# A change to a kernel

A Trainium2 kernel in raw Bass. Each change is traced through the code before it is run; then its result is given, and at the end why.

## The inputs

From the reference program:

~~~python
D_MODEL = 1024
BATCH = 1
SEQ = 512
DEPTH = 2
GRID_W = 64
CTX_LEN = 256
N_MIXERS = 2
N_ATTN_LAYERS = (DEPTH + 1) // 2
N_GLA_LAYERS = DEPTH // 2
ALPHA = (2.0 * DEPTH) ** 0.25
BETA = (8.0 * DEPTH) ** -0.25
LN_EPS = 1e-5
DIFF_HEADS = 8
DIFF_HEAD_DIM = D_MODEL // DIFF_HEADS // 2
Q_BLOCK = 128
ROPE_BASE = 10000.0
ROT_FREQS = DIFF_HEAD_DIM // 4
GLA_HEADS = 4
GLA_DK = D_MODEL // 2 // GLA_HEADS
GLA_DV = D_MODEL // GLA_HEADS
GLA_GATE_RANK = 16
GLA_TAU = 16.0
GLA_CHUNK = 64
N_EXPERTS = 16
N_GROUPS = 4
EXPERTS_PER_GROUP = N_EXPERTS // N_GROUPS
TOP_K = 2
D_EXPERT = D_MODEL // 2
MOE_BLOCK = 128
kernel_name = 'hybrid_diffattn_gla_grouped_moe_prefix'
_drawn_inputs = setup_inputs
def setup_inputs(seed: int = 0) -> dict:
    key = jax.random.key(seed)
    ks = jax.random.split(key, 24)
    def nrm(k, shape, scale):
        return jax.random.normal(k, shape, jnp.float32) * scale
    dk_tot = GLA_HEADS * GLA_DK
    dv_tot = GLA_HEADS * GLA_DV
    return {
        'x': nrm(ks[0], (BATCH, SEQ, D_MODEL), 1.0),
        'c': nrm(ks[1], (BATCH, D_MODEL), 1.0),
        'ctx': nrm(ks[2], (BATCH, CTX_LEN, D_MODEL), 1.0),
        'c_ctx': nrm(ks[3], (D_MODEL,), 1.0),
        'ada_w': nrm(ks[4], (DEPTH, D_MODEL, 6 * D_MODEL), D_MODEL ** -0.5),
        'ada_b': nrm(ks[5], (DEPTH, 6 * D_MODEL), 0.02),
        'ln_g': 1.0 + nrm(ks[6], (DEPTH, 2, D_MODEL), 0.02),
        'ln_b': nrm(ks[7], (DEPTH, 2, D_MODEL), 0.02),
        'attn_w_qkv': nrm(ks[8], (N_ATTN_LAYERS, D_MODEL, 3 * D_MODEL), D_MODEL ** -0.5),
        'attn_w_o': nrm(ks[9], (N_ATTN_LAYERS, D_MODEL, D_MODEL), BETA * D_MODEL ** -0.5),
        'attn_lambda': nrm(ks[10], (N_ATTN_LAYERS, 4, DIFF_HEAD_DIM), 0.1),
        'attn_subln_g': 1.0 + nrm(ks[11], (N_ATTN_LAYERS, 2 * DIFF_HEAD_DIM), 0.02),
        'gla_w_in': nrm(ks[12], (N_GLA_LAYERS, D_MODEL, 2 * dk_tot + 2 * dv_tot), D_MODEL ** -0.5),
        'gla_wg_down': nrm(ks[13], (N_GLA_LAYERS, 2, D_MODEL, GLA_GATE_RANK), D_MODEL ** -0.5),
        'gla_wg_up': nrm(ks[14], (N_GLA_LAYERS, 2, GLA_GATE_RANK, dk_tot), GLA_GATE_RANK ** -0.5),
        'gla_bg': nrm(ks[15], (N_GLA_LAYERS, 2, dk_tot), 0.1),
        'gla_norm_g': 1.0 + nrm(ks[16], (N_GLA_LAYERS, GLA_DV), 0.02),
        'gla_w_o': nrm(ks[17], (N_GLA_LAYERS, dv_tot, D_MODEL), BETA * dv_tot ** -0.5),
        'router_w': nrm(ks[18], (D_MODEL, N_EXPERTS), D_MODEL ** -0.5),
        'router_b': nrm(ks[19], (N_EXPERTS,), 0.01),
        'moe_w_gate': nrm(ks[20], (DEPTH, N_EXPERTS, D_MODEL, D_EXPERT), D_MODEL ** -0.5),
        'moe_w_up': nrm(ks[21], (DEPTH, N_EXPERTS, D_MODEL, D_EXPERT), D_MODEL ** -0.5),
        'moe_w_down': nrm(ks[22], (DEPTH, N_EXPERTS, D_EXPERT, D_MODEL), BETA * D_EXPERT ** -0.5),
    }
def setup_inputs(seed=0):
    import zlib
    import numpy as np
    out = dict(_drawn_inputs(seed))
    spreads = {}
    factors = {'attn_subln_g': 4.037, 'gla_bg': 2.956, 'gla_norm_g': 5.367}
    for name, (base, spread) in spreads.items():
        noise = np.random.default_rng([zlib.crc32(name.encode()), seed]).standard_normal(out[name].shape)
        drawn = base * np.exp(spread * noise) if base else spread * noise
        out[name] = jnp.asarray(drawn.astype(out[name].dtype))
    for name, factor in factors.items():
        out[name] = (out[name] * factor).astype(out[name].dtype)
    return out
~~~

## The kernel

This version passes the check below. Parts that the changes do not touch are left out, as marked.

~~~python
from contextlib import ExitStack
import math
import numpy as np
import concourse.bass as bass
from concourse import mybir
ALU = mybir.AluOpType
ACT = mybir.ActivationFunctionType
F32 = mybir.dt.float32
I32 = mybir.dt.int32
AX = mybir.AxisListType
P = 128
D = 1024
KC = D // P
SEQ, CTX = 512, 256
TOK = SEQ + CTX
LT, CT = SEQ // P, CTX // P
NT = LT + CT
ALPHA = 4.0 ** 0.25
EPS = 1e-5
HEADS, HD = 8, 64
# ... lines 21 to 29 left out
TILES = [NT, LT]
HB = P // 2
NTHR = TOK // HB
POS = NE // 2
RANK_AT = [0, 2, 5, 6, 9, 10, 13, 14, 1, 15, 12, 11, 8, 7, 4, 3]
MAXP = [31, 23]
PADB = MAXP[0] + 3
ROWC = 128
STREAM = [("ada", 0, j) for j in range(4)]
# ... lines 39 to 45 left out
GLA0 = len(STREAM)
# ... lines 47 to 76 left out
LAYER0_COUNTS = {
# ... lines 78 to 89 left out
    "y_all": 1,
    "scat": 192,
# ... lines 92 to 104 stand in the diff
    "lgk": 64,
    "ya_ld0": 64,
# ... lines 107 to 109 left out
def after(l, name, v):
    return v + (LAYER0_COUNTS[name] if l else 0)
def constants():
    ident = np.eye(P, dtype=np.float32)
# ... lines 114 to 129 left out
    cs = np.stack([np.cos(ang), np.sin(ang)], 1).astype(np.float32).reshape(P, 2 * SEQ)
# ... lines 131 to 135 left out
    row = np.zeros((P, ROWC), np.float32)
# ... lines 137 to 144 left out
def build(nc, a, out, consts, dumps=None):
    dumps = dumps or {}
    stack = ExitStack()
    with stack:
        def sb(name, cols, dt=F32, parts=P):
            return stack.enter_context(nc.sbuf_tensor(name, [parts, cols], dt))
        def sem(name):
            return stack.enter_context(nc.semaphore(name))
        def dram(name, shape, dt=F32):
            return nc.dram_tensor(name, shape, dt, kind="Internal").ap()
        ring = sb("ring", RING * SLOT)
        A0, A1, A2, A3 = (sb(f"arena{i}", NT * D) for i in range(4))
# ... lines 157 to 163 stand in the diff
        rowc = cst[:, 4 * P:4 * P + ROWC]
        thr, key0, rank_at, half0, jrow = (rowc[:, 0:NTHR], rowc[:, 12:28], rowc[:, 28:44], rowc[:, 44:60],
                                           rowc[:, 60:60 + MAXP[0]])
        modd = dram("mod_rows", [2, 2, 6 * D])
        pad = dram("expert_rows", [PADB * P, D])
        xsave = dram("x_between_layers", [SEQ, D])
        cur = [0]
        def take(n):
            cur[0] += n
            return sm[:, cur[0] - n:cur[0]]
        c_raw, c_act = take(16), take(16)
        modc = [take(32) for _ in range(2)]
# ... lines 176 to 179 left out
        bst, mv, sd, nmu = take(12), take(2), take(2), take(2)
        W2 = take(12)
# ... lines 182 to 187 stand in the diff
        tabI = idx32[:, 12:135]
        peI, ldI, finI = tabI[:, 0:62], tabI[:, 62:118], tabI[:, 118:123]
# ... lines 190 to 199 left out
        modc_ld = sem("mod_cols_loaded")
        xt_mm = sem("x_transposed")
        ht_l = sem("h_latent_ready")
        ht_c = sem("h_context_ready")
        S = {}
        for n in ("proj_mm", "qraw", "rot_mm", "rope_cos", "rope_done", "ctx_ev", "v_mm", "v_ev",
                  "sc_mm", "sc_half", "maxed", "exped", "pmix", "at_mm", "at_ev_lo", "at_ev_hi", "o_mm", "o_ev",
                  "lam_ld", "lam_a", "lam_b", "rms_sqrt", "dve", "act", "pool",
                  "cs_ld", "xres_ld", "routerw_ld",
# ... lines 209 to 222 stand in the diff
        X = [A2[:, :].rearrange("p (t n) -> p t n", t=NT), A1[:, :].rearrange("p (t n) -> p t n", t=NT)]
        qT = A2[:, 0:4 * TOK].rearrange("p (h t) -> p h t", h=4)
        kT = A2[:, 4 * TOK:8 * TOK].rearrange("p (h t) -> p h t", h=4)
        vA = A3[:, 0:NT * 512].rearrange("p (t n) -> p t n", t=NT)
        PR = [A3[:, NT * 512 + i * 2 * TOK:NT * 512 + (i + 1) * 2 * TOK].rearrange("p (m k) -> p m k", m=2) for i in range(2)]
# ... lines 228 to 233 left out
        ADAT = [[A3[:, 1024:1536]], [half1[:, 0, :], half1[:, 1, :]], [A0[:, 4096 + i * 512:4608 + i * 512] for i in range(3)]]
        ADAB = [[A3[:, 1536:2048]], [half1[:, 2, :], half1[:, 3, :]], [A0[:, 2048 + i * 512:2560 + i * 512] for i in range(3)]]
# ... lines 236 to 242 stand in the diff
        RT = A0[:, 2048:4096]
        xrow = A0[:, 0:D]
        xT = A0[:, D:2 * D].rearrange("p (c t) -> p c t", c=KC)
        gsil, gate = A0[:, 2 * D:2 * D + FE], A0[:, 2 * D + FE:3 * D]
        gT = A0[:, 3 * D:3 * D + FE].rearrange("p (c t) -> p c t", c=4)
        ysb = A0[:, 4 * D:5 * D]
# ... lines 249 to 255 stand in the diff
        R1 = A2[:, 0:LT * D].rearrange("p (t n) -> p t n", t=LT)
        QK = A3[:, 0:4096].rearrange("p (h k t) -> p h k t", h=GH, k=2)
        KX = A3[:, 4096:5120].rearrange("p (h t) -> p h t", h=GH)
# ... lines 259 to 262 left out
        LS = W0[:, 1536:3072].rearrange("p (d t) -> p d t", d=2)
# ... lines 264 to 266 left out
        VARO = A0[:, 1536:2048].rearrange("p (k t) -> p k t", k=4)
        VARD = [A0[:, 2048 + 768 * i:2816 + 768 * i].rearrange("p (k t) -> p k t", k=6) for i in range(2)]
        KXG = A0[:, 3584:4096].rearrange("p (d t) -> p d t", d=2)
# ... lines 270 to 275 left out
        def bcast_row(ap_1d, n):
            return ap_1d.unsqueeze(0).to_broadcast([P, n])
# ... lines 278 to 297 left out
        def expert_stream(eng, l, stream, passed):
            with eng.Fori(1, POS) as m:
                o = 28 * stream - 4
                e = eng.value_load(ldI[0:1, bass.ds(4 * m + o, 1)], min_val=2, max_val=NE - 1)
                for i, done in enumerate(("u_mm", "g_mm", "yd_mm")):
                    r = eng.value_load(ldI[0:1, bass.ds(4 * m + o + 1 + i, 1)], min_val=1, max_val=2 * MAXP[l])
                    eng.wait_ge(L[l][done], r)
                    eng.sem_inc(passed, 1)
                    expert_load(eng, l, i, e, stream)
# ... lines 307 to 325 left out
        def _(sp):
# ... lines 327 to 339 left out
            def store_rows(ph):
                sp.wait_ge(ada_row, (4, 12, 24)[ph])
                for i, tile in enumerate(ADAT[ph]):
                    for q in range(4):
                        l, js, ps = rows_of(ph, i, q)
                        dst = modd[l].rearrange("s (j q n) -> q s j n", q=4, n=P)[q, :, js, :]
                        sp.dma_start(dst, tile[ps, :].rearrange("p (j n) -> p j n", j=4)).then_inc(ada_st[ph], 16)
            def free(p):
                q = before(p)
                kind, l, j = STREAM[q]
                if kind == "moe":
# ... lines 351 to 357 stand in the diff
                    sp.wait_ge(L[1]["rows2_ld"], after(1, "rows2_ld", 48))
                elif kind == "wo":
                    last = turns(l).index(("o", TILES[l] - 1))
                    sp.wait_ge(L[l]["turn_use"], after(l, "turn_use", last + 1))
                else:
                    sp.wait_ge(ring_used, used_value(q))
            def issue(p):
                if p >= RING:
                    free(p)
# ... lines 367 to 372 stand in the diff
                src = a["x"][0][t * P:(t + 1) * P, :] if t < LT else a["ctx"][0][(t - LT) * P:(t - LT + 1) * P, :]
                sp.dma_start(xst[:, t, :], src).then_inc(x_ld, 16)
# ... lines 375 to 394 left out
            for i in (0, 1, 2):
                free(MOE0 + i)
                expert_load(sp, 0, i, 0, 0)
            store_rows(2)
# ... lines 399 to 418 stand in the diff
        def _(pe):
# ... lines 420 to 422 left out
            def ada(n, dst):
# ... lines 424 to 426 left out
                for c in range(KC):
                    for q in range(4):
# ... lines 429 to 445 stand in the diff
            pe.wait_ge(silu_c, 1)
            for n in range(4):
                if n >= 2:
# ... lines 449 to 455 stand in the diff
            for hg in range(2):
                base = 4 + 3 * hg
                if hg:
                    pe.wait_ge(S["o_ev"], NT * 4 * hg)
# ... lines 460 to 617 left out
            def moe(l):
# ... lines 619 to 630 left out
                pe.sem_inc(E["yd_mm"], 1)
# ... lines 632 to 636 left out
                with pe.Fori(0, MAXP[l]) as j:
                    with pe.If(j + 1 < nb):
# ... lines 639 to 674 left out
                        mm.then_inc(E["yd_mm"], 1)
            pe.wait_ge(S["o_ev"], 48)
            pe.wait_ge(ada_row, 24)
# ... lines 678 to 687 stand in the diff
                if h == 0:
# ... lines 689 to 691 left out
                    pe.wait_ge(S["gq_ev"], i - 1)
# ... lines 693 to 699 stand in the diff
                        mm = pe.matmul(bank[2 + i % 2][:, 0:CTX], w[:, c, h * P:(h + 1) * P], hT[:, c, SEQ:TOK],
                                       start=(c == 0), stop=(c == KC - 1))
                    mm.then_inc(S["gk_mm"], 1)
                if h == 3:
                    pe.wait_ge(S["gq_mm"], i + 1)
# ... lines 705 to 712 stand in the diff
            for c in range(KC):
                mm = pe.matmul(bank[1][0:64, 0:CTX], wdn[:, c, :], hT[:, c, SEQ:TOK], start=(c == 0), stop=(c == KC - 1))
# ... lines 715 to 826 left out
            for t in range(LT):
                outputs(GH - 1, t)
# ... lines 829 to 834 stand in the diff
            def link(ins):
                cnt[0] += 1
                ins.then_inc(S["act"], 1)
                act.wait_ge(S["act"], cnt[0])
# ... lines 839 to 848 stand in the diff
            act.activation(lam4[:, 2:4], lam4[:, 0:2], ACT.Exp).then_inc(S["lam_b"], 1)
            context_h(0)
            for hg in range(2):
                if hg:
                    act.wait_ge(S["o_mm"], NT * 4 * hg)
                    act.wait_ge(ada_st[1], 128)
                for i in range(8 * hg, 8 * hg + 8):
                    hb, dst = i % 4, (qT, kT)[(i % 8) // 4]
# ... lines 857 to 866 left out
                scale = float(HD) ** -0.5
# ... lines 868 to 946 left out
            def moe(l):
                E = L[l]
                act.wait_ge(E["tbl"], 1)
                nb = act.value_load(finI[0:1, 2:3], min_val=9, max_val=MAXP[l] + 1)
                def turned(j):
# ... lines 952 to 959 stand in the diff
                turned(0)
                act.dma_start(xrow, pad[P:2 * P, :]).then_inc(E["gath"], 16)
                with act.Fori(0, MAXP[l]) as j:
                    with act.If(j + 1 < nb):
                        for h in range(2):
                            act.wait_ge(E["g_mm"], 2 * j + h + 1)
                            act.activation(gsil[:, h * 256:(h + 1) * 256], gbank[h], ACT.Silu).then_inc(E["silu"], 1)
                        turned(j + 1)
# ... lines 968 to 1006 stand in the diff
            act.wait_ge(S["gd_mm"], 1)
            act.activation(gdT[0:64, 0:SEQ], bank[0][0:64, :], ACT.Copy)
            act.activation(gdT[0:64, SEQ:TOK], bank[1][0:64, 0:CTX], ACT.Copy).then_inc(S["gd_ev"], 1)
# ... lines 1010 to 1016 stand in the diff
                act.activation(dst, bank[6 + n % 2][:, :], ACT.Copy if j < 4 else ACT.Silu).then_inc(S["gv_ev"], 1)
# ... lines 1018 to 1033 left out
            bias = lambda n: bstot[:, n:n + 1]
# ... lines 1035 to 1118 left out
        def _(v):
            cnt = [0]
            def link(ins):
                cnt[0] += 1
                ins.then_inc(S["dve"], 1)
                v.wait_ge(S["dve"], cnt[0])
            def ada(n, src):
# ... lines 1126 to 1128 left out
                cols = slice((m % 4) * P, (m % 4 + 1) * P)
                if m == 0:
                    v.wait_ge(adab_ld[ph], 64 * len(ADAB[ph]))
# ... lines 1132 to 1141 stand in the diff
            v.memset(ADAB[0][0], 0.0).then_inc(S["init"], 1)
            for n in range(4):
# ... lines 1144 to 1148 left out
            for i in range(2):
                ins = v.tensor_tensor_reduce(out=Z[:, i * HD:(i + 1) * HD], in0=lv4[:, 2 * i, :], in1=lv4[:, 2 * i + 1, :], scale=1.0, scalar=0.0,
# ... lines 1151 to 1157 left out
            for hg in range(2):
                for i in range(8 * hg, 8 * hg + 8):
                    hb, dst = i % 4, (qT, kT)[(i % 8) // 4]
# ... lines 1161 to 1224 left out
            def rms_rows(l):
# ... lines 1226 to 1232 left out
                for t in range(n):
# ... lines 1234 to 1236 left out
                    g = normg[l].unsqueeze(1).to_broadcast([P, nh, w])
                    if t == 0:
# ... lines 1239 to 1246 stand in the diff
                link(v.reciprocal(sd[:, col:col + 1], sd[:, col:col + 1]))
                v.scalar_tensor_tensor(nmu[:, col:col + 1], mv[:, 0:1], -1.0, sd[:, col:col + 1], ALU.mult, ALU.mult
                                       ).then_inc(L[l][name_r], 1)
            def mixer_norm(l):
                for t in range(TILES[l]):
# ... lines 1252 to 1254 left out
                    v.wait_ge(L[l]["rows2_ld"], after(l, "rows2_ld", 48 if t < LT else 64))
                    for h in range(2):
                        ins = v.tensor_tensor(Z[:, h * 512:(h + 1) * 512], bank[4 * (t % 2) + h][:, :], gm[:, h * 512:(h + 1) * 512], ALU.mult)
                    ins.then_inc(L[l]["z_done"], 1)
# ... lines 1259 to 1265 stand in the diff
                m = n * 16
                Mv, PM, aff = RT[:, 0:m], RT[:, 96:112 + m], RT[:, 208:208 + m]
# ... lines 1268 to 1310 left out
            def route_2(l):
# ... lines 1312 to 1370 left out
                for s in range(2):
                    ins = v.tensor_reduce(pet[:, :, s], bj[:, s], AX.X, ALU.add)
# ... lines 1373 to 1380 left out
            def moe(l):
# ... lines 1382 to 1384 left out
                def turned(j):
                    v.wait_ge(E["xt"], j + 1)
# ... lines 1387 to 1392 stand in the diff
                        for h in range(2):
                            v.wait_ge(E["silu"], 2 * j + h + 1)
                            cols = slice(h * 256, (h + 1) * 256)
                            v.tensor_tensor(gate[:, cols], bank[3][:, cols], gsil[:, cols], ALU.mult).then_inc(E["gmul"], 1)
                        for h in range(2):
                            v.wait_ge(E["gt_mm"], 2 * j + h + 1)
                            v.tensor_copy(gT[:, 2 * h:2 * h + 2, :], gtbank[h].rearrange("p (c t) -> p c t", c=2)).then_inc(E["gt_ev"], 1)
# ... lines 1400 to 1425 stand in the diff
                v.wait_ge(S["ls_exp"], h + 1)
                bg = bgc[:, 4 * d + h:4 * d + h + 1]
# ... lines 1428 to 1430 left out
                for o, w in [(b * P, P) for b in range(4)] + [(SEQ, CTX)]:
                    src, dst = LS[:, d, o:o + w], gb[:, d, o:o + w]
                    if d:
                        src, dst = src[:, ::-1], dst[:, ::-1]
                    one = ones[:, 0:1].to_broadcast([P, w])
                    ins = v.tensor_tensor_scan(dst, one, src, 0.0, ALU.mult, ALU.add)
# ... lines 1437 to 1520 left out
            mixer_norm(1)
# ... lines 1522 to 1527 stand in the diff
            def link(ins):
                cnt[0] += 1
                ins.then_inc(S["pool"], 1)
                g.wait_ge(S["pool"], cnt[0])
# ... lines 1532 to 1534 left out
            for i in range(16):
                hb, dst = i % 4, (qT, kT)[(i % 8) // 4]
# ... lines 1537 to 1539 left out
                g.tensor_tensor(dst[:, hb, 0:SEQ], qraw[i % 2], cosT, ALU.mult).then_inc(S["rope_cos"], 1)
                if i % 8 == 7:
                    l = i // 8
# ... lines 1543 to 1549 stand in the diff
                w = (P, DV)[l]
                gsrc = (a["attn_subln_g"][0], a["gla_norm_g"][0])[l]
                g.dma_start(normg[l], gsrc.unsqueeze(0).to_broadcast([P, w])).then_inc(L[l]["rows_ld"], 16)
                g.dma_start(rwt, a["router_w"].rearrange("(p c) e -> p c e", c=KC)).then_inc(S["routerw_ld"], 16)
            def mixer_rows(l):
# ... lines 1555 to 1592 left out
                g.wait_ge(E["turn_use"], after(l, "turn_use", turns(l).index(("o", TILES[l] - 1)) + 1))
                for i in (1, 2):
                    expert_load(g, l, i, 1, 1)
            def dispatch(l):
# ... lines 1597 to 1604 stand in the diff
            def gate_weights():
                link(g.memset(wdn, 0.0))
                g.sem_inc(S["wz"], 1)
                for d in range(2):
# ... lines 1609 to 1656 stand in the diff
            dispatch(0)
# ... lines 1658 to 1705 left out
~~~

## The check

Each version is built for the chip and then run in the instruction-level simulator with its race detector on. The run must end, and the outputs must be finite and agree with the reference within bounds. A version can fail by a data race, a semaphore race, a deadlock, NaN or inf, wrong values, a read of memory that it has not written, or a refusal by the build. The simulator fills memory that was never written with NaN and refuses most reads of bytes that still belong to an earlier tile. The race detector takes semaphore waits and drains, with what follows from them, as order. Queue order serves between TensorE's matmuls and transposes, except in the row-tile case below; on another engine it does not order a compute instruction's write after an earlier compute instruction's read, whatever the distance. It also counts as data races, when nothing orders them, two engines on one PSUM bank and 32-partition quadrant, reads included; two matmuls from different row tiles of one tiling mode into one bank and quadrant; and two Pool instructions in which different Q7 cores both read or both write the same 16 partitions, the cores being counted from each operand's start partition. A wait on an engine's compute instruction covers its earlier compute instructions. Most reads of SBUF or PSUM bytes last written under another tensor's name are refused, padding included.

## Change 1, to the kernel above

~~~diff
--- before.py
+++ after.py
@@ -92,13 +92,14 @@
     "mask": 1,
     "rank_mm": 1,
     "dest": 1,
-    "xfin": 6,
+    "xfin": 4,
+    "diag": 1,
+    "pd_mm": 6,
     "z2_done": 6,
     "bn2": 6,
     "ln2_sqrt": 6,
     "ln2_r": 6,
     "ln2_n": 6,
-    "ya_scaled": 6,
     "rows_ld": 16,
     "rows2_ld": 64,
     "rows3_ld": 64,
@@ -157,7 +158,7 @@
         cst = sb("cst", 4 * P + ROWC)
         cs = sb("cos_sin_or_masks", 8 * P)
         U = sb("union_small", 1792)
-        sm = sb("small", 372)
+        sm = sb("small", 388)
         idx32 = sb("idx32", 140, I32)
         bank = [stack.enter_context(nc.psum_tensor(f"bank{i}", [P, 512], F32)) for i in range(8)]
         ident, rot, tri, ones = (cst[:, i * P:(i + 1) * P] for i in range(4))
@@ -182,6 +183,7 @@
         bgc = take(8)
         epst = take(1)
         rb = take(16)
+        lnc = take(16)
         bstot, etot = take(24), take(12)
         ctot = [8, 22]
         destI = idx32[:, 0:12]
@@ -209,14 +211,14 @@
                   "gq_mm", "gq_ev", "gk_mm", "gk_ev", "gv_mm", "gv_ev", "gd_mm", "gd_ev",
                   "gw_ld", "gu_mm", "ls_exp", "ls_done", "lv_arg", "lv_exp", "lv_mul", "lv_mm", "lv_ev",
                   "tl_exp", "tl_done", "kc_exp", "kc_done", "kc_mm", "kc_ev", "st_mm", "st_ev", "off_mm", "off_ev", "go_mm", "go_ev",
-                  "gss", "wz", "router_b_ld", "passed", "bg_ld", "xsave_st", "mask_ld", "init", "outst", "sp_passed"):
+                  "gss", "wz", "router_b_ld", "passed", "xsave_st", "mask_ld", "lnc_ld", "t2_mm", "h2", "init", "outst", "yfill"):
             S[n] = sem(n)
         L = [{n: sem(n) for n in LAYER0_COUNTS}]
         L.append(dict(L[0]))
         for l in range(2):
             L[l].update({n: sem(f"{n}{l}") for n in (
                 "tbl", "gath",
-                "xt", "xt_a", "xt_v", "g_mm", "u_mm", "silu", "gmul", "gt_mm", "gt_ev", "yd_mm", "y_a", "y_v", "y_st", "yfill")})
+                "xt", "xt_a", "xt_v", "g_mm", "u_mm", "silu", "gmul", "gt_mm", "gt_ev", "yd_mm", "y_a", "y_v", "y_st")})
         block = stack.enter_context(nc.Block())
         hT = A0[:, :].rearrange("p (c t) -> p c t", c=KC)
         xst = A1[:, :].rearrange("p (t n) -> p t n", t=NT)
@@ -236,7 +238,8 @@
         oT = [A0[:, i * D:(i + 1) * D].rearrange("p (c t) -> p c t", c=KC) for i in range(2)]
         HF = [[A1[:, t * D:(t + 1) * D] for t in range(NT)], [A2[:, t * D:(t + 1) * D] for t in range(LT)]]
         htmp = A0[:, 2 * D:3 * D]
-        gmc = A0[:, 5 * D:6 * D]
+        gmc = A3[:, 3 * D:4 * D]
+        lng2, lnb2 = A1[:, 0:D], A1[:, D:2 * D]
         scf, shf = A0[:, 4 * D:5 * D], A0[:, 5 * D:6 * D]
         gm, lng, lnb, Z = (A3[:, i * D:(i + 1) * D] for i in range(4))
         lamv = A3[:, 0:4 * HD]
@@ -249,7 +252,9 @@
         gbank = [bank[2][:, 0:256], bank[7][:, 0:256]]
         gtbank = [bank[4][:, 0:256], bank[2][:, 256:512]]
         YB = [A1, A2]
-        yab = [[YB[l][:, (2 * i + k) * D:(2 * i + k + 1) * D] for i in range(3) for k in range(2)] for l in range(2)]
+        yab = [[YB[l][:, i * D:(i + 1) * D] for i in range(6)] for l in range(2)]
+        yab[1] += [A0[:, 2 * D:3 * D], A0[:, 3 * D:4 * D]]
+        DIAG = [A3[:, 4 * D + k * P:4 * D + (k + 1) * P] for k in range(2 * NT + 1)]
         normg = [U[:, 256:256 + P], U[:, 256:256 + DV]]
         rwt = U[:, 0:128].rearrange("p (c n) -> p c n", c=KC)
         V1 = A1[:, :].rearrange("p (t n) -> p t n", t=NT)
@@ -351,7 +356,7 @@
                     i = j % 3
                     v = sp.value_load(finI[0:1, (0, 1, 2)[i]:(1, 2, 3)[i]], min_val=8, max_val=2 * MAXP[l] + 2)
                     sp.wait_ge(L[l][("u_mm", "g_mm", "yd_mm")[i]], v)
-                    sp.sem_inc(S["sp_passed"], 1)
+                    sp.sem_inc(S["passed"], 1)
                 elif kind == "gap":
                     sp.wait_ge(S["go_mm"], 16)
                     sp.wait_ge(S["xres_ld"], 16 * (NT + LT))
@@ -367,6 +372,8 @@
                 sp.dma_start(slot(p), src_of(p) if STREAM[p][0] != "moe" else None).then_inc(ring_ld[SLOT_OF[p]], 16)
             for p in range(4):
                 issue(p)
+            for k, name in enumerate(("ln_g", "ln_b")):
+                sp.dma_start(lnc[:, k * KC:(k + 1) * KC], a[name][0, 1].rearrange("(p c) -> p c", c=KC)).then_inc(S["lnc_ld"], 16)
             sp.wait_ge(S["init"], 2)
             load_bias(0)
             for t in range(NT):
@@ -399,20 +406,19 @@
             mod_cols(sp, 1, 2)
             for l in range(2):
                 for p in range(GLA0, MOEBASE[1] if l else GLA0):
-                    if p == GLA0 + 3:
-                        sp.wait_ge(L[0]["z2_done"], NT)
+                    if p == GLA0 + 2:
+                        sp.wait_ge(L[0]["pd_mm"], NT)
                     if STREAM[p][0] != "gap":
                         issue(p)
                     if p == GLA0:
                         sp.wait_ge(S["rope_done"], 16)
-                        for m in range(2):
-                            sp.wait_ge(L[m]["yfill"], 16)
+                        sp.wait_ge(S["yfill"], 32)
                         sp.dma_start(cs[:, :], consts[:, 4 * P + ROWC + 2 * SEQ:NCONST]).then_inc(S["mask_ld"], 16)
                 for i in range(3 if l else 0):
                     free(MOEBASE[l] + i)
                     expert_load(sp, l, i, 0, 0)
                 sp.wait_ge(L[l]["tbl"], 1)
-                expert_stream(sp, l, 0, S["sp_passed"])
+                expert_stream(sp, l, 0, S["passed"])
             for q in range(len(STREAM) - RING, len(STREAM)):
                 sp.wait_ge(ring_ld[SLOT_OF[q]], 16 * loads(q))
         @block.tensor
@@ -429,17 +435,38 @@
                         mm = pe.matmul(dst[32 * q:32 * q + 2, :], cw[:, c, :], w[:, c, q * P:(q + 1) * P],
                                        start=(c == 0), stop=(c == KC - 1))
                 mm.then_inc(ring_used, 1)
-            def transpose_x(l):
-                nl = X[0] if l else xst
+            def transpose_x():
                 for c in range(KC):
                     if c >= 3:
-                        pe.wait_ge(ht_l, KC * l + c - 2)
-                        pe.wait_ge(ht_c, KC * l + c - 2)
+                        pe.wait_ge(ht_l, c - 2)
+                        pe.wait_ge(ht_c, c - 2)
                     for t in range(NT):
                         b = bank[c % 3] if t < LT else bank[3 + c % 3]
                         o = (t % LT) * P
-                        mm = pe.transpose(b[:, o:o + P], nl[:, t, :].rearrange("p (q c) -> p c q", c=KC)[:, c, :], ident)
+                        mm = pe.transpose(b[:, o:o + P], xst[:, t, :].rearrange("p (q c) -> p c q", c=KC)[:, c, :], ident)
                     mm.then_inc(xt_mm, 1)
+            def fetched(l, t):
+                pe.wait_ge(L[l][f"ya_ld{t % 3}"], after(l, f"ya_ld{t % 3}", 32 * (t // 3 + 1)))
+            def weigh(t):
+                fetched(0, t)
+                if t == 0:
+                    pe.wait_ge(L[0]["diag"], 1)
+                if t >= 2:
+                    pe.wait_ge(L[0]["z2_done"], t - 1)
+                for h in range(2):
+                    for k in range(2):
+                        mm = pe.matmul(bank[4 + 2 * (t % 2) + h][:, :], DIAG[k * NT + t], yab[0][2 * (t % 3) + k][:, h * 512:(h + 1) * 512],
+                                       start=(k == 0), stop=(k == 1))
+                mm.then_inc(L[0]["pd_mm"], 1)
+            def turn_x(t):
+                pe.wait_ge(L[0]["ln2_n"], t + 1)
+                if t >= 2:
+                    pe.wait_ge(S["h2"], t - 1 if t < LT else t)
+                b = bank[0:2] if t in (0, 2) else bank[2:4]
+                for c in range(KC):
+                    mm = pe.transpose(b[c // 4][:, (c % 4) * P:(c % 4 + 1) * P],
+                                      X[0][:, t, :].rearrange("p (q c) -> p c q", c=KC)[:, c, :], ident)
+                mm.then_inc(S["t2_mm"], 1)
             pe.wait_ge(const_ld, 48)
             for i in range(2):
                 pe.transpose(bank[6 + i][:, 0:P], ident, ident)
@@ -449,7 +476,7 @@
                     pe.wait_ge(ada_row, n - 1)
                 ada(n, bank[6 + n % 2][:, 0:P])
             pe.wait_ge(x_ld, 16 * NT)
-            transpose_x(0)
+            transpose_x()
             pe.wait_ge(ht_l, KC)
             pe.wait_ge(ht_c, KC)
             k_blk = 0
@@ -678,10 +705,12 @@
             mixer_out(0)
             ranks(0)
             moe(0)
-            pe.wait_ge(L[0]["xfin"], NT)
-            transpose_x(1)
-            pe.wait_ge(ht_l, 2 * KC)
-            pe.wait_ge(ht_c, 2 * KC)
+            weigh(0)
+            weigh(1)
+            for t in range(LT):
+                weigh(t + 2)
+                turn_x(t)
+            pe.wait_ge(S["h2"], LT)
             for i in range(8):
                 part, h = divmod(i, 4)
                 p = GLA0 + part
@@ -693,7 +722,11 @@
                 for c in range(KC):
                     mm = pe.matmul(bank[i % 2][:, :], w[:, c, h * P:(h + 1) * P], hT[:, c, 0:SEQ], start=(c == 0), stop=(c == KC - 1))
                 mm.then_inc(S["gq_mm"], 1)
+                if i < CT:
+                    turn_x(LT + i)
                 if part:
+                    if h == 0:
+                        pe.wait_ge(S["h2"], NT)
                     if h >= 2:
                         pe.wait_ge(S["gk_ev"], h - 1)
                     for c in range(KC):
@@ -705,8 +738,8 @@
                     if part:
                         pe.wait_ge(S["gk_mm"], 4)
                     pe.sem_inc(ring_used, 1)
-            pe.wait_ge(S["gw_ld"], 64)
-            pe.wait_ge(S["wz"], 2)
+            pe.wait_ge(S["gw_ld"], 96)
+            pe.wait_ge(S["wz"], 1)
             pe.wait_ge(S["gq_ev"], 8)
             for c in range(KC):
                 pe.matmul(bank[0][0:64, :], wdn[:, c, :], hT[:, c, 0:SEQ], start=(c == 0), stop=(c == KC - 1))
@@ -829,6 +862,19 @@
             mixer_out(1)
             ranks(1)
             moe(1)
+            pe.wait_ge(L[1]["y_all"], after(1, "y_all", 1))
+            pe.wait_ge(L[1]["diag"], after(1, "diag", 1))
+            for t in range(LT):
+                for h in range(2):
+                    pe.matmul(bank[2 * t + h][:, :], DIAG[2 * LT], X[1][:, t, h * 512:(h + 1) * 512], start=True, stop=False,
+                              skip_group_check=True)
+            for t in range(LT):
+                fetched(1, t)
+                for h in range(2):
+                    for k in range(2):
+                        mm = pe.matmul(bank[2 * t + h][:, :], DIAG[k * LT + t], yab[1][2 * t + k][:, h * 512:(h + 1) * 512],
+                                       start=False, stop=(k == 1), skip_group_check=True)
+                mm.then_inc(L[1]["pd_mm"], 1)
         @block.scalar
         def _(act):
             cnt = [0]
@@ -839,10 +885,10 @@
             act.wait_ge(const_ld, 48)
             act.activation(c_act, c_raw, ACT.Silu).then_inc(silu_c, 1)
             def context_h(l):
-                act.wait_ge(modc_ld, 16 * 2 * (l + 1))
+                act.wait_ge(modc_ld, 16 * 2)
                 mvv = modc[l].rearrange("p (v s c) -> p v s c", v=2, s=2)
                 for c in range(KC):
-                    act.wait_ge(xt_mm, KC * l + c + 1)
+                    act.wait_ge(xt_mm, c + 1)
                     act.activation(hT[:, c, SEQ:TOK], bank[3 + c % 3][:, 0:CTX], ACT.Identity,
                                    bias=mvv[:, 0, 1, c:c + 1], scale=mvv[:, 1, 1, c:c + 1]).then_inc(ht_c, 1)
             act.wait_ge(S["lam_a"], 1)
@@ -952,8 +998,7 @@
                     act.wait_ge(E["xt"], j + 1)
                     act.activation(xT[:, 4:8, :], bank[1][:, :].rearrange("p (c t) -> p c t", c=4), ACT.Copy).then_inc(E["xt_a"], 1)
                 act.sem_inc(E["y_a"], 1)
-                for m in range(2):
-                    act.wait_ge(L[m]["yfill"], 16)
+                act.wait_ge(S["yfill"], 32)
                 act.dma_start(pad[(PADB - 1) * P:, :], X[l][:, 0, :]).then_inc(E["y_st"], 16)
                 act.wait_ge(E["scat"], after(l, "scat", 32 * TILES[l]))
                 act.dma_start(xrow, pad[0:P, :]).then_inc(E["gath"], 16)
@@ -968,39 +1013,58 @@
                         act.dma_start(xrow, pad[bass.ds(j * P + 2 * P, P), :]).then_inc(E["gath"], 16)
                         act.wait_ge(E["yd_mm"], j + 2)
                         act.wait_ge(E["y_st"], 16 * (j + 1))
-                        act.activation(ysb[:, 0:512], bank[5][:, :], ACT.Copy).then_inc(E["y_a"], 1)
+                        if l == 0:
+                            act.activation(ysb[:, 0:512], bank[5][:, :], ACT.Copy).then_inc(E["y_a"], 1)
                         act.wait_ge(E["y_a"], j + 2)
                         act.wait_ge(E["y_v"], j + 2)
                         act.dma_start(pad[bass.ds(j * P, P), :], ysb).then_inc(E["y_st"], 16)
                 stores = act.value_load(finI[0:1, 3:4], min_val=16, max_val=16 * PADB)
                 act.wait_ge(E["y_st"], stores)
                 act.sem_inc(E["y_all"], 1)
-                n = TILES[l]
-                def scale(t):
-                    ya = yab[l][2 * (t % 3)]
-                    name = f"ya_ld{t % 3}"
-                    act.wait_ge(E[name], after(l, name, 32 * (t // 3 + 1)))
-                    act.activation(ya, ya, ACT.Copy, scale=W2[:, t:t + 1]).then_inc(E["ya_scaled"], 1)
-                scale(0)
-                scale(1)
-                for t in range(n):
+                def normal(t):
                     act.wait_ge(E["bn2"], after(l, "bn2", t + 1))
                     if t:
                         act.wait_ge(E["ln2_n"], after(l, "ln2_n", t))
                     act.activation(sd[:, 1:2], mv[:, 1:2], ACT.Sqrt, bias=epst).then_inc(E["ln2_sqrt"], 1)
                     act.wait_ge(E["ln2_r"], after(l, "ln2_r", t + 1))
-                    x = X[l][:, t, :]
-                    act.activation(x, x, ACT.Identity, bias=nmu[:, 1:2], scale=sd[:, 1:2]).then_inc(E["ln2_n"], 1)
-                    if t + 2 < n:
-                        scale(t + 2)
+                    if l == 0:
+                        x = X[0][:, t, :]
+                        act.activation(x, x, ACT.Identity, bias=nmu[:, 1:2], scale=sd[:, 1:2]).then_inc(E["ln2_n"], 1)
+                    else:
+                        for h in range(2):
+                            b = bank[2 * t + h][:, :]
+                            ins = act.activation(b, b, ACT.Identity, bias=nmu[:, 1:2], scale=sd[:, 1:2])
+                        ins.then_inc(E["ln2_n"], 1)
+                if l == 0:
+                    for t in range(NT):
+                        normal(t)
+                        if 1 <= t < LT:
+                            modulated(t - 1)
+                        if t == LT - 1:
+                            modulated(t)
+                else:
+                    for t in range(LT):
+                        normal(t)
+            def modulated(t):
+                s = 0 if t < LT else 1
+                mvv = modc[1].rearrange("p (v s c) -> p v s c", v=2, s=2)
+                if t == 0:
+                    act.wait_ge(S["lnc_ld"], 33)
+                act.wait_ge(S["t2_mm"], t + 1)
+                b = bank[0:2] if t in (0, 2) else bank[2:4]
+                for c in range(KC):
+                    ins = act.activation(hT[:, c, t * P:(t + 1) * P], b[c // 4][:, (c % 4) * P:(c % 4 + 1) * P], ACT.Identity,
+                                         bias=mvv[:, 0, s, c:c + 1], scale=mvv[:, 1, s, c:c + 1])
+                ins.then_inc(S["h2"], 1)
             mixer_out(0)
             moe(0)
-            context_h(1)
             for i in range(8):
                 part, h = divmod(i, 4)
                 act.wait_ge(S["gq_mm"], i + 1)
                 act.activation(QK[:, h, part, :], bank[i % 2][:, :], ACT.Copy, scale=(DK ** -0.5 if part == 0 else 1.0)
                                ).then_inc(S["gq_ev"], 1)
+                if i < CT:
+                    modulated(LT + i)
                 if part:
                     act.wait_ge(S["gk_mm"], h + 1)
                     act.activation(KX[:, h, :], bank[2 + i % 2][:, 0:CTX], ACT.Copy).then_inc(S["gk_ev"], 1)
@@ -1010,7 +1074,7 @@
             inv = 1.0 / TAU
             def project(n):
                 j, t = vr_tiles[n]
-                if j == 4 and t == 0:
+                if n == 0:
                     act.wait_ge(S["xsave_st"], 16 * LT)
                 act.wait_ge(S["gv_mm"], n + 1)
                 dst = (V1 if j < 4 else R1)[:, t, (j % 2) * 512:(j % 2 + 1) * 512]
@@ -1132,10 +1196,10 @@
                 one = 1.0 if j in (2, 3, 8, 9) else 0.0
                 v.scalar_tensor_tensor(ADAT[ph][m // 4][:, cols], src, one, ADAB[ph][m // 4][:, cols], ALU.add, ALU.add).then_inc(ada_row, 1)
             def latent_h(l):
-                v.wait_ge(modc_ld, 16 * 2 * (l + 1))
+                v.wait_ge(modc_ld, 16 * 2)
                 mvv = modc[l].rearrange("p (v s c) -> p v s c", v=2, s=2)
                 for c in range(KC):
-                    v.wait_ge(xt_mm, KC * l + c + 1)
+                    v.wait_ge(xt_mm, c + 1)
                     v.tensor_scalar(hT[:, c, 0:SEQ], bank[c % 3][:, :], mvv[:, 1, 0, c:c + 1], mvv[:, 0, 0, c:c + 1],
                                     ALU.mult, ALU.add).then_inc(ht_l, 1)
             v.memset(epst, EPS).then_inc(S["init"], 1)
@@ -1239,8 +1303,8 @@
                         v.wait_ge(L[l]["rows_ld"], after(l, "rows_ld", 16))
                     v.tensor_tensor(o, o, g, ALU.mult).then_inc(L[l]["on_rdy"], 1)
             def stats(l, t, x, name_bn, name_sqrt, name_r, col):
-                link(v.bn_stats(bst[:, 0:6], x[:, 0:512]))
-                link(v.bn_stats(bst[:, 6:12], x[:, 512:1024]))
+                link(v.bn_stats(bst[:, 0:6], x[0]))
+                link(v.bn_stats(bst[:, 6:12], x[1]))
                 v.bn_aggr(mv, bst.rearrange("p (k s) -> p k s", k=2)).then_inc(L[l][name_bn], 1)
                 v.wait_ge(L[l][name_bn], after(l, name_bn, t + 1))
                 v.wait_ge(L[l][name_sqrt], after(l, name_sqrt, t + 1))
@@ -1259,7 +1323,7 @@
                     v.wait_ge(L[l]["z_done"], after(l, "z_done", t + 1))
                     x = X[l][:, t, :]
                     link(v.scalar_tensor_tensor(x, x, ALPHA, Z, ALU.mult, ALU.add))
-                    stats(l, t, x, "bn", "ln_sqrt", "ln_r", 0)
+                    stats(l, t, (x[:, 0:512], x[:, 512:1024]), "bn", "ln_sqrt", "ln_r", 0)
             def route(l):
                 n = TILES[l]
                 E = L[l]
@@ -1387,6 +1451,24 @@
                     v.tensor_copy(xT[:, 0:4, :], bank[0][:, :].rearrange("p (c t) -> p c t", c=4)).then_inc(E["xt_v"], 1)
                 v.sem_inc(E["y_v"], 1)
                 turned(0)
+                n = TILES[l]
+                for k in range(2 * n):
+                    ins = v.tensor_scalar(DIAG[k], ident, W2[:, k:k + 1], None, ALU.mult)
+                if l:
+                    ins = v.tensor_scalar(DIAG[2 * n], ident, ALPHA, None, ALU.mult)
+                ins.then_inc(E["diag"], 1)
+                if l == 0:
+                    v.wait_ge(S["lnc_ld"], 32)
+                    v.wait_ge(modc_ld, 64)
+                    sh, sc = (modc[1][:, k * 16:(k + 1) * 16].rearrange("p (s c) -> p s c", s=2) for k in range(2))
+                    g, b = (lnc[:, k * KC:(k + 1) * KC].unsqueeze(1).to_broadcast([P, 2, KC]) for k in range(2))
+                    fold = bstot[:, 0:16].rearrange("p (s c) -> p s c", s=2)
+                    link(v.tensor_tensor(fold, sc, b, ALU.mult))
+                    link(v.tensor_tensor(sh, sh, fold, ALU.add))
+                    link(v.tensor_tensor(sc, sc, g, ALU.mult))
+                    v.sem_inc(S["lnc_ld"], 1)
+                else:
+                    v.wait_ge(E["rows3_ld"], after(l, "rows3_ld", 48))
                 with v.Fori(0, MAXP[l]) as j:
                     with v.If(j + 1 < nb):
                         v.wait_ge(E["u_mm"], j + 1)
@@ -1400,26 +1482,45 @@
                         turned(j + 1)
                         v.wait_ge(E["yd_mm"], j + 2)
                         v.wait_ge(E["y_st"], 16 * (j + 1))
-                        v.tensor_copy(ysb[:, 512:1024], bank[6][:, :]).then_inc(E["y_v"], 1)
-                n = TILES[l]
-                for t in range(n):
-                    x = X[l][:, t, :]
-                    ya, yb = yab[l][2 * (t % 3)], yab[l][2 * (t % 3) + 1]
-                    v.wait_ge(E["ya_scaled"], after(l, "ya_scaled", t + 1))
+                        if l == 0:
+                            v.tensor_copy(ysb[:, 512:1024], bank[6][:, :]).then_inc(E["y_v"], 1)
+                        else:
+                            v.tensor_tensor(ysb[:, 0:512], bank[5][:, :], gm[:, 0:512], ALU.mult).then_inc(E["y_a"], 1)
+                            v.tensor_tensor(ysb[:, 512:1024], bank[6][:, :], gm[:, 512:1024], ALU.mult).then_inc(E["y_v"], 1)
+            def combine_0():
+                E = L[0]
+                for t in range(NT):
+                    x, z, gr = X[0][:, t, :], yab[0][2 * (t % 3)], gm if t < LT else gmc
+                    v.wait_ge(E["pd_mm"], t + 1)
                     if t == 0:
-                        v.wait_ge(E["rows3_ld"], after(l, "rows3_ld", 64 if l == 0 else 48))
-                    link(v.scalar_tensor_tensor(ya, yb, W2[:, n + t:n + t + 1], ya, ALU.mult, ALU.add))
-                    v.tensor_tensor(ya, ya, gm if t < LT else gmc, ALU.mult).then_inc(E["z2_done"], 1)
-                    v.wait_ge(E["z2_done"], after(l, "z2_done", t + 1))
-                    link(v.scalar_tensor_tensor(x, x, ALPHA, ya, ALU.mult, ALU.add))
-                    stats(l, t, x, "bn2", "ln2_sqrt", "ln2_r", 1)
+                        v.wait_ge(E["rows3_ld"], 32)
+                    for h in range(2):
+                        cols = slice(h * 512, (h + 1) * 512)
+                        ins = v.tensor_tensor(z[:, cols], bank[4 + 2 * (t % 2) + h][:, :], gr[:, cols], ALU.mult)
+                    ins.then_inc(E["z2_done"], 1)
+                    v.wait_ge(E["z2_done"], t + 1)
+                    link(v.scalar_tensor_tensor(x, x, ALPHA, z, ALU.mult, ALU.add))
+                    stats(0, t, (x[:, 0:512], x[:, 512:1024]), "bn2", "ln2_sqrt", "ln2_r", 1)
+            def combine_1():
+                E = L[1]
+                def scaled(t):
+                    v.wait_ge(E["ln2_n"], after(1, "ln2_n", t + 1))
+                    for h in range(2):
+                        cols = slice(h * 512, (h + 1) * 512)
+                        ins = v.tensor_tensor(X[1][:, t, cols], bank[2 * t + h][:, :], lng[:, cols], ALU.mult)
+                    ins.then_inc(E["z2_done"], 1)
+                for t in range(LT):
+                    v.wait_ge(E["pd_mm"], after(1, "pd_mm", t + 1))
+                    stats(1, t, (bank[2 * t][:, :], bank[2 * t + 1][:, :]), "bn2", "ln2_sqrt", "ln2_r", 1)
+                    if t:
+                        scaled(t - 1)
+                scaled(LT - 1)
             rms_rows(0)
             mixer_norm(0)
             route(0)
             route_2(0)
             moe(0)
-            latent_h(1)
-            v.wait_ge(ht_l, 2 * KC)
+            combine_0()
             v.wait_ge(S["mask_ld"], 16)
             def log_sigmoid(h, d):
                 gb = GB[h % 2]
@@ -1522,6 +1623,7 @@
             route(1)
             route_2(1)
             moe(1)
+            combine_1()
         @block.gpsimd
         def _(g):
             cnt = [0]
@@ -1543,7 +1645,7 @@
                     g.wait_ge(S["v_mm"], NT * (l + 1))
                     w = slice(l * PADB // 2 * P, (l + 1) * PADB // 2 * P)
                     g.dma_start(pad[w, :].rearrange("(b p) n -> p b n", p=P),
-                                cs[:, :].unsqueeze(1).to_broadcast([P, PADB // 2, D])).then_inc(L[l]["yfill"], 16)
+                                cs[:, :].unsqueeze(1).to_broadcast([P, PADB // 2, D])).then_inc(S["yfill"], 16)
             def row(l, s, vec):
                 return bcast_row(modd[l][s, vec * D:(vec + 1) * D], D)
             def small_rows(l):
@@ -1597,8 +1699,7 @@
                 E = L[l]
                 n = TILES[l]
                 g.wait_ge(E["dest"], after(l, "dest", 1))
-                for m in range(2):
-                    g.wait_ge(L[m]["yfill"], 16)
+                g.wait_ge(S["yfill"], 32)
                 for k in range(2 * n):
                     g.indirect_dma_start(out=pad, out_offset=bass.IndirectOffsetOnAxis(ap=destI[:, k:k + 1], axis=0),
                                          in_=HF[l][k % n], in_offset=None).then_inc(E["scat"], 16)
@@ -1609,48 +1710,60 @@
                     g.dma_start(wdn[:, :, 32 * d:32 * d + RANK], a["gla_wg_down"][0, d].rearrange("(p c) r -> p c r", c=KC)).then_inc(S["gw_ld"], 16)
                     g.dma_start(wup[32 * d:32 * d + RANK, :], a["gla_wg_up"][0, d]).then_inc(S["gw_ld"], 16)
                 for d in range(2):
-                    g.dma_start(bgc[:, 4 * d:4 * d + 4], a["gla_bg"][0, d].rearrange("(h p) -> p h", p=P), allow_slow_non_contiguous=True).then_inc(S["bg_ld"], 16)
-                g.wait_ge(S["bg_ld"], 32)
-                g.sem_inc(S["wz"], 1)
+                    g.dma_start(bgc[:, 4 * d:4 * d + 4], a["gla_bg"][0, d].rearrange("(h p) -> p h", p=P), allow_slow_non_contiguous=True).then_inc(S["gw_ld"], 16)
             def moe(l):
                 E = L[l]
                 n = TILES[l]
                 g.wait_ge(E["tbl"], 1)
+                def passed():
+                    g.sem_inc(S["passed"], 1)
+                def final_rows(*dst):
+                    for to, name in zip(dst, ("ln_g", "ln_b")):
+                        g.dma_start(to, bcast_row(a[name][l, 1], D)).then_inc(E["rows3_ld"], 16)
+                g.dma_start(gm, row(l, 0, 5)).then_inc(E["rows3_ld"], 16)
+                if l == 0:
+                    g.dma_start(gmc, row(l, 1, 5)).then_inc(E["rows3_ld"], 16)
+                else:
+                    final_rows(lng, lnb)
                 if l == 0:
                     gate_weights()
                 expert_stream(g, l, 1, S["passed"])
                 last = g.value_load(finI[0:1, 4:5], min_val=16, max_val=16 * PADB)
                 g.wait_ge(E["gath"], last)
-                g.sem_inc(S["passed"], 1)
-                g.dma_start(gm, row(l, 0, 5)).then_inc(E["rows3_ld"], 16)
-                if l == 0:
-                    g.dma_start(gmc, row(l, 1, 5)).then_inc(E["rows3_ld"], 16)
-                g.dma_start(lng, bcast_row(a["ln_g"][l, 1], D)).then_inc(E["rows3_ld"], 16)
-                g.dma_start(lnb, bcast_row(a["ln_b"][l, 1], D)).then_inc(E["rows3_ld"], 16)
-                g.wait_ge(E["y_all"], after(l, "y_all", 1))
+                passed()
+                stored = g.value_load(finI[0:1, 3:4], min_val=16, max_val=16 * PADB)
+                g.wait_ge(E["y_st"], stored)
+                passed()
                 def fetch(t):
+                    i = 2 * (t if l else t % 3)
                     for k in range(2):
-                        g.indirect_dma_start(out=yab[l][2 * (t % 3) + k], out_offset=None, in_=pad,
+                        g.indirect_dma_start(out=yab[l][i + k], out_offset=None, in_=pad,
                                              in_offset=bass.IndirectOffsetOnAxis(ap=destI[:, k * n + t:k * n + t + 1], axis=0)
                                              ).then_inc(E[f"ya_ld{t % 3}"], 16)
-                fetch(0)
-                fetch(1)
-                fetch(2)
-                for t in range(n):
-                    x = X[l][:, t, :]
-                    if t + 3 < n:
-                        g.wait_ge(E["bn2"], after(l, "bn2", t + 1))
-                        fetch(t + 3)
-                    g.wait_ge(E["ln2_n"], after(l, "ln2_n", t + 1))
-                    if t == 0:
-                        g.wait_ge(E["rows3_ld"], after(l, "rows3_ld", 64 if l == 0 else 48))
-                    link(g.tensor_tensor(x, x, lng, ALU.mult))
-                    g.tensor_tensor(x, x, lnb, ALU.add).then_inc(E["xfin"], 1)
-                    g.wait_ge(E["xfin"], after(l, "xfin", t + 1))
-                    if l:
+                for t in range(LT - (l == 0)):
+                    fetch(t)
+                if l == 0:
+                    for t in range(3, NT):
+                        g.wait_ge(E["bn2"], t - 2)
+                        fetch(t)
+                    g.wait_ge(E["bn2"], LT)
+                    final_rows(lng2, lnb2)
+                    g.wait_ge(E["bn2"], NT)
+                    g.wait_ge(E["rows3_ld"], 64)
+                    for t in range(LT):
+                        x = X[0][:, t, :]
+                        g.wait_ge(S["t2_mm"], t + 1)
+                        link(g.tensor_tensor(x, x, lng2, ALU.mult))
+                        g.tensor_tensor(x, x, lnb2, ALU.add).then_inc(E["xfin"], 1)
+                        g.wait_ge(E["xfin"], t + 1)
+                        g.dma_start(xsave[t * P:(t + 1) * P, :], x).then_inc(S["xsave_st"], 16)
+                else:
+                    for t in range(LT):
+                        x = X[1][:, t, :]
+                        g.wait_ge(E["z2_done"], after(l, "z2_done", t + 1))
+                        g.tensor_tensor(x, x, lnb, ALU.add).then_inc(E["xfin"], 1)
+                        g.wait_ge(E["xfin"], after(l, "xfin", t + 1))
                         g.dma_start(out[0][t * P:(t + 1) * P, :], x).then_inc(S["outst"], 16)
-                    elif t < LT:
-                        g.dma_start(xsave[t * P:(t + 1) * P, :], x).then_inc(S["xsave_st"], 16)
             g.wait_ge(S["o_mm"], 48)
             g.wait_ge(S["o_ev"], 48)
             mixer_rows(0)
~~~

### Trace

1. Hunks in order.
- Counts: `xfin` 6→4, new `diag` 1 and `pd_mm` 6, `ya_scaled` gone.
- `sm` grows by 16 columns (64 bytes per partition) for `lnc`.
- Semaphores: `sp_passed`, `bg_ld`, per-layer `yfill` go; `lnc_ld`, `t2_mm`, `h2`, one `yfill` come.
- Views: `gmc` at A3[3D:4D], `lng2/lnb2` at A1[0:2D], `yab[1]` gains A0[2D:4D], 13 `DIAG` blocks at A3[4D:4D+1664].
- SP: `passed`, loads of `lnc`, wait `pd_mm` NT at GLA0+2, `yfill` 32.
- PE: `weigh` in banks 4-7, `turn_x` in banks 0-3, interleaved projections, `gw_ld` 96, `wz` 1, layer-1 accumulation in all banks.
- ACT: `normal`, `modulated`, `yfill` 32, the `xsave_st` wait at n==0.
- DVE: diagonals, folding into `modc[1]`, `ysb` times `gm` in layer 1, `combine_0`, `combine_1`.
- Pool: early `gm`, new `fetch` schedule, split finish, merged semaphores.

2. Build side. Semaphores: five names go (`sp_passed`, `bg_ld`, two `yfill`, `ya_scaled`), six come (`lnc_ld`, `t2_mm`, `h2`, `yfill`, `diag`, `pd_mm`), net one more. `DIAG` ends at 4096+1664=5760, below 6144. DVE and ACT read and write PSUM in fp32, Pool touches only SBUF, and one output is 512 columns. `modulated` is defined before `moe(0)` is called. Nothing printed is illegal.

3. Merged semaphores. Can `passed` race between SP and Pool? No printed wait names it. `yfill` gets 16+16 and every wait is 32, so both must be in. `gw_ld` gets 4·16+2·16=96 and the wait is 96. `wz` gets 1 and the wait is 1, after `link(g.memset(wdn, 0.0))`.

4. `lnc_ld`: two DMAs give 32, DVE waits 32, then `v.sem_inc(S["lnc_ld"], 1)` follows three linked ops. ACT waits 33, which only the completed fold can give. Closed by `link(v.tensor_tensor(sc, sc, g, ALU.mult))`.

5. `rows3_ld`, layer 0: `gm` and `gmc` give 32. Can `lng2/lnb2` fill DVE's wait for 32? They are issued after `g.wait_ge(E["bn2"], LT)`, and `bn2` follows that wait on DVE. Closed. Pool waits 64 in all. Layer 1: three loads, wait 64+48.

6. Layer-0 fetches. t=0,1,2 use slots (0,1),(2,3),(4,5) and `ya_ld0..2`, 32 each. t=3 waits `bn2` ≥ 1 and reuses `ya_ld0` for 64. `bn2`=1 follows `pd_mm` 1, which follows PE's wait for `ya_ld0` 32. So the first wait was met before the second pair was issued. t=5 waits `bn2` 3 likewise. The slot's read and the in-place `z` are finished too. `lng2/lnb2` overwrite slots 0,1 after `bn2` 4, that is after tile 3.

7. Layer-0 PE, banks. `weigh(t)` uses 4,5 for even t and 6,7 for odd; t=2 waits `z2_done` 1, t=5 waits 4. `turn_x` uses 0,1 for t=0,2 and 2,3 for 1,3,4,5; waits on `h2` are 1,2,4,5 for t=2..5. t=4 needs `h2` 4, which covers tile 3 in banks 2,3. Projection i=0 waits `h2` 4, and `gk` in banks 2,3 waits `h2` 6. No conflict.

8. Deadlock there? PE: weigh 0,1,2, turn 0, weigh 3, turn 1, weigh 4, turn 2, weigh 5, turn 3. ACT: normal 0, normal 1, mod 0, normal 2, mod 1, normal 3, mod 2, mod 3, normal 4, 5. weigh 5 needs `z2_done` 4, which needs the tile 2 stats, hence normal 2, hence mod 0 and turn 0. Both are earlier. mod 1 needs turn 1, after weigh 3, which needs `z2_done` 2. No cycle. SP's `pd_mm` wait at GLA0+2 depends on no slot after GLA0+1.

9. hT overwrites the expert buffers in A0. Is the last `xrow` gather ordered before `modulated(0)`? Pool waits `gath` last and `y_st` stored before `fetch(0)`; `ya_ld0` leads through PE to `t2_mm` 1. Closed. QK writes over `gm/gmc` follow normal(5), which waits `ln2_r` 6, after DVE's reads.

10. Layer 1, buffers. `fetch(3)` writes A0[2D:4D], where `gsil`, `gate`, `gT` lay. Their readers precede `yd_mm`, the `ysb` copies and the stores counted in `y_st`, which Pool waited on. No overlap in memory: tiles 0-3 use eight distinct blocks.

11. Layer 1, semaphore of the fetches. The loop is now `for t in range(LT - (l == 0)): fetch(t)`, so for l=1 t runs 0,1,2,3 with no wait between. Each issues two DMAs on `E[f"ya_ld{t % 3}"]`. t=0 and t=3 both name `ya_ld0`. The base is 64 from layer 0.
PE waits `fetched(1, 0)`: `ya_ld0` ≥ 64+32=96. Four DMAs, 64 increments, can be outstanding on it: two into `yab[1][0..1]`, two into `yab[1][6..7]`.
Can anything hold `fetch(3)` until that wait is met? Pool has no wait between `fetch(0)` and `fetch(3)`; the old `bn2` wait is now inside `if l == 0`. PE's seeding matmuls do not gate Pool.
Does the queue order the completions? The Trainium skill's DMA page says that two DMAs in flight sharing one semaphore can meet a wait early, since the 16 engines finish independently, and that nothing orders DMAs across engines. It asks for one semaphore per in-flight slot. So 96 can be made up partly of tile 3's increments while tile 0's rows have not landed.
`fetched(1, 3)` waits 128, the full total, and is sound; `ya_ld1` and `ya_ld2` have one pair each.

12. Remaining layer-1 places. `y_a`: ACT's increment of 1 comes before the dummy store that DVE's first `y_st` wait needs, so the order is fixed. PE seeds banks 0-7 after `y_all`, which follows all stores and hence the reads of banks 5 and 6. `start=True` covers each bank once and later groups add with `start=False`. ACT's in-place PSUM write follows `ln2_r`; DVE reads again after `ln2_n`. Pool's `lnb` add follows `z2_done`, itself after DVE's `rows3_ld` wait. No further fault. W2's own write-to-read link for `DIAG` lies in left-out lines.

13. Weighing. One fault stands: in layer 1 the wait for `ya_ld0` at 96 can be met by increments of `fetch(0)` or `fetch(3)`. It is present in the program's ordering on every schedule, since Pool issues both pairs unconditionally. Values would probably come out right when completions happen in issue order, but the race detector looks at what orders them. The consequence is tile 0's matmul reading unordered bytes, yet its cause is the shared counter, so a semaphore race is the forecast.

Verdict before the run: it fails with a semaphore race (chance of passing: 10 in 100).

### Result

The version failed with a data race.

~~~text
PsumBankConflict: PSUM bank conflict (core 0): PE WRITE(bank1) and the earlier Activation READ(bank1) both use PSUM bank 1, partitions 0-31, and nothing orders them: the earlier instruction is Activation instruction #823 and engine PE is only synchronized with Activation instructions through #822.
Prior Instruction I-5843 : ACT Activation wait:S[xt1]>=R[Activation_tmp_5840] out=[dt.float32@arena0_set+1536:[[6144, 128], [1, 512]]] in=[dt.float32@bank1_set:[[512, 128], [1, 512]], 0, 1, 0] func=ActivationFunctionType.Copy  update:S[xt_a1]++1
Current Instruction I-4405 :  PE Matmult out=[dt.float32@bank1_set:[[512, 128], [1, 512]]] in=[dt.float32@arena1_set+512:[[6144, 128], [1, 512]], dt.float32@arena3_set+5120:[[6144, 128], [1, 128]]] start_tensor_calc=True stop_tensor_calc=False tile_size=(128, 128) tile_position=(0, 0) 
~~~

## Trying a fix

The message pairs PE's layer-1 seed of `bank[1]` (inputs `arena1`+512, half 1 of `X[1]` tile 0, and `arena3`+5120, which is `DIAG[2 * LT]`) with ACT #823, the `turned` copy of `bank[1]` into `xT`. PE is synchronized through ACT #822 only. After the last `turned(j + 1)`, ACT formerly issued the `ysb` copy, whose `y_a` count it awaited, which covered the copy. The new `if l == 0:` leaves layer 1 without it: ACT waits for DVE counts and `y_st`, then `y_all` is raised by a `sem_inc`, which does not wait for the copy. The block last turned likely has no consumer. ACT must await its own `xt_a`; `turned(0)` gives 1 and `turned(j + 1)` gives `j + 2`. The other unsupplied order is step 11's: `fetch(3)` may fill PE's wait for `ya_ld0` at 96, so Pool must first await that 96.

~~~diff
--- before.py
+++ after.py
@@ -1016,4 +1016,6 @@
                         if l == 0:
                             act.activation(ysb[:, 0:512], bank[5][:, :], ACT.Copy).then_inc(E["y_a"], 1)
+                        else:
+                            act.wait_ge(E["xt_a"], j + 2)
                         act.wait_ge(E["y_a"], j + 2)
                         act.wait_ge(E["y_v"], j + 2)
@@ -1742,4 +1744,6 @@
                                              ).then_inc(E[f"ya_ld{t % 3}"], 16)
                 for t in range(LT - (l == 0)):
+                    if t == 3:
+                        g.wait_ge(E["ya_ld0"], after(l, "ya_ld0", 32))
                     fetch(t)
                 if l == 0:
~~~

`xt_a` is per layer, so `j + 2` is exactly the copy just issued, and `y_all` then carries it to PE. DVE's `bank[0]` read precedes its `y_a` and `y_v` increments, and the SiLU reads precede #823. Pool's wait for 96 needs only layer 0's 64 and `fetch(0)`, so no cycle arises, and `fetch(3)` increments after those PE counts. No count changes. The remaining risk is a fault later in layer 1, which the stopped run had not reached. Chance of passing: 80 in 100.

The patched version passed the check.

The run confirms that no fault remains that the check finds; it was not run on a chip. Both waits add a real order, so the patch cures. `fetch(3)` no longer starts before `fetch(0)` has landed, an overlap given up; no run tested that hunk alone. The forecast's "after those PE counts" holds for the increments that PE's wait counts, not for that wait itself. Only the last trip's `xt_a` wait is needed for the seed, so one wait for `nb` before `y_all` would also serve. The try's "likely has no consumer" rests on left-out PE lines; the message shows only that PE had no order with that copy.

## Why change 1 failed

The deciding rule is the check's: two engines on one PSUM bank and quadrant need an order, reads included. Before the change, the `ysb` copy on ACT gave it, since a wait on an engine's compute instruction covers its earlier compute instructions. The PSUM page of the Trainium skill says that a sequencer instruction's increment does not show that engine work has completed.

For step 11's counter, an increment that a wait did not count is safe only when it is ordered after that wait or after the increments that it counted. Before the change, the `bn2` wait gave that order.

The PSUM page makes a real overlap a `PSUM_COLLISION`. The intervening store makes one improbable, so harm on a chip is unclear (not run).

The trace in hindsight. Step 12 went wrong: "PE seeds banks 0-7 after `y_all`, which follows all stores and hence the reads of banks 5 and 6." It named eight banks and closed two, and assumed that `y_all` covered ACT's earlier engine work. Listing ACT's reads of banks 0-7 would have shown `bank[1]` in `turned`. Step 12's "No further fault" is false as well.

Step 11's hazard stands in the failing version's code: two pairs outstanding on `ya_ld0`, with a wait at 96 against 128 in all. The patched version does not have it, because Pool awaits 96 before `fetch(3)`. No run shows how the checker would report it.

Step 13's "One fault stands" is false, since the bank fault stands as well. Step 13 also omitted that PE's seeding matmuls come before `fetched(1, 0)`, so PE reaches the bank fault first.

To carry over. When a change moves an engine's last instruction in a loop to another engine, list that engine's earlier PSUM accesses and find a wait on a completion increment, or a drain, that still orders each before another engine uses the bank. A sequencer `sem_inc` alone does not.
